# A change to a kernel

A Trainium2 kernel in raw Bass. Each change is traced through the code before it is run; then its result is given, and at the end why.

## The inputs

From the reference program:

~~~python
D_MODEL = 1024
BATCH = 1
SEQ = 512
DEPTH = 1
CHUNK = 64
HEAD_DIM = 64
SWA_Q_HEADS = 8
SWA_KV_HEADS = 2
SWA_WINDOW = 128
WINDOW_CHUNKS = SWA_WINDOW // CHUNK
SWA_BLOCK = 128
FOX_HEADS = 4
SB_HEADS = 4
ATTN_BLOCK = 128
MIX_HEADS = SWA_Q_HEADS + FOX_HEADS + SB_HEADS
MIX_WIDTH = MIX_HEADS * HEAD_DIM
A_Q = SWA_Q_HEADS * HEAD_DIM
A_KV = SWA_KV_HEADS * HEAD_DIM
B_W = FOX_HEADS * HEAD_DIM
C_W = SB_HEADS * HEAD_DIM
IN_SPLITS = (A_Q, A_KV, A_KV, B_W, B_W, B_W, FOX_HEADS, C_W, C_W, C_W)
IN_WIDTH = A_Q + 2 * A_KV + 3 * B_W + FOX_HEADS + 3 * C_W
N_EXPERTS = 32
TOP_K = 4
D_EXPERT = D_MODEL
SWIGLU_LIMIT = 7.0
SWIGLU_ALPHA = 1.702
EXPERT_BLOCK = 256
EPS = 1e-5
kernel_name = "hybrid_chunk_causal_swa_fox_stickbreak_moe"
_drawn_inputs = setup_inputs
def setup_inputs(seed: int = 0) -> dict:
    key = jax.random.key(seed)
    ks = jax.random.split(key, 20)
    nrm = lambda k, shape, s: jax.random.normal(k, shape, jnp.float32) * s
    d = D_MODEL
    return {
        "x": nrm(ks[0], (BATCH, SEQ, d), 1.0),
        "c": nrm(ks[1], (BATCH, d), 1.0),
        "norm1_gain": 1.0 + nrm(ks[2], (DEPTH, d), 0.05),
        "norm2_gain": 1.0 + nrm(ks[3], (DEPTH, d), 0.05),
        "ada_w": nrm(ks[4], (DEPTH, d, 6 * d), 0.5 * d ** -0.5),
        "ada_b": nrm(ks[5], (DEPTH, 6 * d), 0.02),
        "w_in": nrm(ks[6], (DEPTH, d, IN_WIDTH), d ** -0.5),
        "attn_sinks": nrm(ks[7], (DEPTH, SWA_Q_HEADS), 1.0),
        "forget_bias": 1.0 + nrm(ks[8], (DEPTH, FOX_HEADS), 0.5),
        "mix_out_gain": 1.0 + nrm(ks[9], (DEPTH, MIX_WIDTH), 0.05),
        "w_out": nrm(ks[10], (DEPTH, MIX_WIDTH, d), MIX_WIDTH ** -0.5),
        "router_w": nrm(ks[11], (DEPTH, d, N_EXPERTS), d ** -0.5),
        "router_b": nrm(ks[12], (DEPTH, N_EXPERTS), 0.01),
        "expert_w_gate_up": nrm(ks[13], (DEPTH, N_EXPERTS, d, 2 * D_EXPERT), d ** -0.5),
        "expert_b_gate_up": nrm(ks[14], (DEPTH, N_EXPERTS, 2 * D_EXPERT), 0.02),
        "expert_w_down": nrm(ks[15], (DEPTH, N_EXPERTS, D_EXPERT, d), D_EXPERT ** -0.5),
        "expert_b_down": nrm(ks[16], (DEPTH, N_EXPERTS, d), 0.02),
        "final_gain": 1.0 + nrm(ks[17], (d,), 0.05),
    }
def setup_inputs(seed=0):
    import zlib
    import numpy as np
    out = dict(_drawn_inputs(seed))
    spreads = {}
    factors = {'attn_sinks': 64.0,
     'mix_out_gain': 2.738,
     'router_b': 12.698,
     'expert_b_gate_up': 8.0,
     'expert_b_down': 21.518}
    for name, (base, spread) in spreads.items():
        noise = np.random.default_rng([zlib.crc32(name.encode()), seed]).standard_normal(out[name].shape)
        drawn = base * np.exp(spread * noise) if base else spread * noise
        out[name] = __import__('jax').numpy.asarray(drawn.astype(out[name].dtype))
    for name, factor in factors.items():
        out[name] = (out[name] * factor).astype(out[name].dtype)
    return out
~~~

## The kernel

This version passes the check below. Parts that the changes do not touch are left out, as marked.

~~~python
from contextlib import ExitStack
import concourse.bass as bass
from concourse import mybir
F32 = mybir.dt.float32
F32R = mybir.dt.float32r
I32 = mybir.dt.int32
U32 = mybir.dt.uint32
ALU = mybir.AluOpType
ACT = mybir.ActivationFunctionType
AX = mybir.AxisListType
P = 128
SEQ, D = 512, 1024
NT, NK = SEQ // P, D // P
HD = 64
CW = 512
SWA_Q, SWA_KV, FOX, SB = 8, 2, 4, 4
HEADS = SWA_Q + FOX + SB
NE, TOPK = 32, 4
MAX_PASSES = NE + (SEQ * TOPK - NE) // P
NP_TAB = MAX_PASSES + 1
AB = 3
LIMIT, ALPHA, EPS = 7.0, 1.702, 1e-5
NEG = -1e30
QSCALE = HD ** -0.5
SLOTS = 6
KQ = 2
SPLITS = 8
GU_CHUNKS, DN_CHUNKS = 2 * D // CW, D // CW
CHUNKS = GU_CHUNKS + DN_CHUNKS
UPC = NK // KQ
UNITS = CHUNKS * UPC
POOL_Q = 1
USEMS = 8
UTURNS = UNITS // USEMS
LEAD = 2
C_QA, C_KA, C_VA = 0, 512, 640
C_QF, C_KF, C_VF, C_FL = 768, 1024, 1280, 1536
C_QS, C_KS, C_VS = 1540, 1796, 2052
KB = 1024
def build_program(nc, x, c, norm1_gain, norm2_gain, ada_w, ada_b, w_in, attn_sinks, forget_bias,
                  mix_out_gain, w_out, router_w, router_b, w_gu, b_gu, w_dn, b_dn, final_gain, out):
    ctx = ExitStack()
    with ctx:
        base = (nc.sbuf_base + 31) // 32 * 32
        def at(name, shape, dt, offset):
            return nc.alloc_sbuf_tensor_at(name, shape, dt, offset=base + offset)
        ring = at("ring", [P, SLOTS, NK, CW], F32, 0)
        cursor = [96 * KB]
        def small(name, shape, dt):
            size = 4
            for s in shape[1:]:
                size *= s
            t = at(name, shape, dt, cursor[0])
            cursor[0] += (size + 31) // 32 * 32
            return t
        ident = small("ident", [P, P], F32)
        ones = small("ones", [P, P], F32)
        tok_id = small("tok_id", [P, NT], F32)
# ... lines 59 to 61 left out
        etab = small("etab", [P, NP_TAB], F32)
        etab_i = small("etab_i", [P, NP_TAB], I32)
        iota_p = small("iota_p", [P, NP_TAB], F32)
        iota_e = small("iota_e", [P, NE], F32)
        ybase = small("ybase", [P, NP_TAB], F32)
# ... lines 67 to 128 left out
        assert base + tail + 864 <= nc.sbuf_usable_end
        osq = at("osq", [P, D], F32, R4 + 12 * KB)
        hss = at("hss", [P, NT, HEADS], F32, R4 + 19 * KB + 512)
        gain2 = at("gain2", [P, D], F32, R4 + 8 * KB)
        rw = at("rw", [P, NK, NE], F32, R3 + 32 * KB)
        rb = at("rb", [P, NE], F32, R3 + 33 * KB)
        logit = at("logit", [P, NT, NE], F32, R3 + 33 * KB + 128)
        top = at("top", [P, NT, 8], F32, R3 + 33 * KB + 640)
        topi = at("topi", [P, NT, 8], U32, R3 + 33 * KB + 768)
        topf = at("topf", [P, NT, TOPK], F32, R3 + 33 * KB + 896)
        hot = at("hot", [P, NT, TOPK, NE], F32, R3 + 34 * KB + 128)
        mask = at("mask", [P, NT, NE], F32, R3 + 36 * KB + 128)
        gates_e = at("gates_e", [P, NT, NE], F32, R3 + 36 * KB + 640)
        gsum = at("gsum", [P, NT, 2], F32, R3 + 37 * KB + 128)
        rest = R2
        hot_w = at("hot_w", [P, NT, TOPK, NE], F32, rest)
        count = at("count", [P, NE], F32, rest + 2 * KB)
        nblk = at("nblk", [P, 2, NE], F32, rest + 2 * KB + 128)
        pend = at("pend", [P, NE], F32, rest + 2 * KB + 384)
        start = at("start", [P, NE], F32, rest + 2 * KB + 640)
        from_pass = at("from_pass", [P, NE], F32, rest + 2 * KB + 768)
        pcmp = at("pcmp", [P, NP_TAB, NE], F32, rest + 3 * KB + 256)
        gT = at("gT", [NE, NT, P], F32, rest + 9 * KB + 256)
        bdn = at("bdn", [NE, D], F32, R1 + 8 * KB)
        bgu = at("bgu", [P, CW], F32, R1 + 12 * KB)
        m = [R0]
        def moe(name, shape, dt):
            size = 4
            for s in shape[1:]:
                size *= s
            t = at(name, shape, dt, m[0])
            m[0] += size
            return t
        w_hi = moe("w_hi", [P, SPLITS, KQ, CW], F32R)
        w_lo = moe("w_lo", [P, SPLITS, KQ, CW], F32R)
        aT_hi = moe("aT_hi", [P, NK, P], F32R)
        aT_lo = moe("aT_lo", [P, NK, P], F32R)
        glu = moe("glu", [P, 2, CW // 2], F32)
        lin = moe("lin", [P, 2, CW // 2], F32)
        sig = moe("sig", [P, 2, CW // 2], F32)
        act_out = moe("act_out", [P, 2, CW // 2], F32)
        y_row = moe("y_row", [P, D], F32)
        gate2_row = moe("gate2_row", [P, D], F32)
# ... lines 172 to 186 left out
        bank = [ctx.enter_context(nc.psum_tensor(f"bank{i}", [P, 512], F32)) for i in range(8)]
        y_dram = nc.dram_tensor("y_slots", [SEQ * TOPK + P, D], F32, kind="Internal").ap()
        h2_dram = nc.dram_tensor("h2_rows", [SEQ, D], F32, kind="Internal").ap()
        res_dram = nc.dram_tensor("residual", [NT, P, D], F32, kind="Internal").ap()
        mod_dram = nc.dram_tensor("mod_row_dram", [1, 4 * D], F32, kind="Internal").ap()
        def sem(name):
            return ctx.enter_context(nc.semaphore(name))
        ring_loaded = [sem(f"ring_loaded{i}") for i in range(SLOTS)]
        heads_loaded = sem("heads_loaded")
        (consts, c_in, x_got, mod1_got, small_got, late_got, x_again, bdn_got, bgu_got) = (sem(n) for n in (
            "consts", "c_in", "x_got", "mod1_got", "small_got", "late_got", "x_again", "bdn_got", "bgu_got"))
        dve_chain, act_chain = sem("dve_chain"), sem("act_chain")
        c_sig, rstd_ready = sem("c_sig"), sem("rstd_ready")
        ssq_ready, var_ready, std_ready = sem("ssq_ready"), sem("var_ready"), sem("std_ready")
        ada_done, ada_summed = sem("ada_done"), sem("ada_summed")
        xn_ready, ht_done, ht_read, ht_mod = sem("xn_ready"), sem("ht_done"), sem("ht_read"), sem("ht_mod")
        proj_done, proj_read = sem("proj_done"), sem("proj_read")
        fz_ready, fl_ready, lfb_ready = sem("fz_ready"), sem("fl_ready"), sem("lfb_ready")
        score_done, score_read, max_ready, exp_ready, swa_ready, tri_ready, sb_read, stick_ready = (sem(n) for n in (
            "score_done", "score_read", "max_ready", "exp_ready", "swa_ready", "tri_ready", "sb_read", "stick_ready"))
        lf_ready, head_gain_got = sem("lf_ready"), sem("head_gain_got")
        acc_ready, sum_done, row_ready, row_stored = (sem(n) for n in ("acc_ready", "sum_done", "row_ready", "row_stored"))
        bias_got = [sem(f"bias_got{i}") for i in range(2)]
        pt_done, pt_read, pv_done, o_read_a, o_read_v = (sem(n) for n in ("pt_done", "pt_read", "pv_done", "o_read_a", "o_read_v"))
        hss_ready, hstd_ready, o_norm, ot_done, ot_read = (sem(n) for n in ("hss_ready", "hstd_ready", "o_norm", "ot_done", "ot_read"))
        mix_done, mix_read, x2_ready = sem("mix_done"), sem("mix_read"), sem("x2_ready")
        h2_ready, h2t_done, h2t_read, h2_stored = (sem(n) for n in ("h2_ready", "h2t_done", "h2t_read", "h2_stored"))
        router_done, gate_z, gate_e, gates_ready, mask_ready, rank_done, tables_ready = (sem(n) for n in (
            "router_done", "gate_z", "gate_e", "gates_ready", "mask_ready", "rank_done", "tables_ready"))
        bdn_ready = sem("bdn_ready")
        gt_done, gt_read, gb_done, resid_ready, res_stored, bgu_ready = (sem(n) for n in (
            "gt_done", "gt_read", "gb_done", "resid_ready", "res_stored", "bgu_ready"))
        split_hi = [sem(f"split_hi{i}") for i in range(USEMS)]
        split_lo = [sem(f"split_lo{i}") for i in range(USEMS)]
        unit_used = [sem(f"unit_used{i}") for i in range(USEMS)]
        pick_step, pick_ready, pick_e_ready = sem("pick_step"), sem("pick_ready"), sem("pick_e_ready")
        ids_done, ids_ready, x_rows_got, xt_done, xt_hi_ready, xt_lo_ready = (sem(n) for n in (
            "ids_done", "ids_ready", "x_rows_got", "xt_done", "xt_hi_ready", "xt_lo_ready"))
        glu_ready = sem("glu_ready")
        lin_ready = [sem(f"lin_ready{i}") for i in range(GU_CHUNKS)]
        sig_ready = sem("sig_ready")
        prod_ready = sem("prod_ready")
        act_ready = [sem(f"act_ready{i}") for i in range(GU_CHUNKS)]
        at_done = [sem(f"at_done{i}") for i in range(GU_CHUNKS)]
        at_hi_ready = [sem(f"at_hi_ready{i}") for i in range(GU_CHUNKS)]
        at_lo_ready = [sem(f"at_lo_ready{i}") for i in range(GU_CHUNKS)]
        y_ready = [sem(f"y_ready{i}") for i in range(DN_CHUNKS)]
        y_stored, y_scaled = sem("y_stored"), sem("y_scaled")
        experts_over = sem("experts_over")
        fin_got, acc_step, fin_ss, fin_var, fin_std, fin_ready = (sem(n) for n in (
            "fin_got", "acc_step", "fin_ss", "fin_var", "fin_std", "fin_ready"))
# ... lines 238 to 242 left out
        PROJ = [(0, "T", t * P, qaT[:, t, :], QSCALE) for t in range(4)]
# ... lines 244 to 246 left out
        QK_JOBS = len(PROJ)
# ... lines 248 to 251 left out
        SWA_JOBS = len(PROJ)
# ... lines 253 to 255 left out
        SB_JOBS = len(PROJ)
        PROJ += [(3, "V", (0, 256 + FOX, [n * P]), (vf[:, n, :], flog[:, n, :]), 1.0) for n in range(NT)]
        GATE_JOBS = len(PROJ)
# ... lines 259 to 265 left out
        JOBS_OF = {-1: list(range(QK_JOBS, SWA_JOBS))}
        for j in range(SWA_JOBS, len(PROJ)):
            JOBS_OF.setdefault(j - SWA_JOBS, []).append(j)
        def ada_chunk(i):
            return [(0, CW, ada_v[:, :, i * CW:(i + 1) * CW])]
        STREAM = [(ada_chunk(i), ada_done, i + 1) for i in range(4)]
# ... lines 272 to 292 left out
        def slot_at(g):
            return g % RING0
        def load_done(g, part):
            return heads_loaded if g == proj_chunk[0] and part < 2 else ring_loaded[slot_at(g)]
# ... lines 297 to 302 left out
        EXPERT_SLOTS = [slot_at(G0), slot_at(G0 + 1), slot_at(G0 + 2), SLOTS - 1, slot_at(G0 + 3), slot_at(G0 + 4)]
        EXPERT_FREE = [STREAM[G0 - RING0 + i][1:] for i in range(3)] + [None] + [STREAM[G0 - RING0 + i][1:] for i in (3, 4)]
        def slot_of(ch):
            return EXPERT_SLOTS[ch]
        ADA_STEPS = [(m, k) for m in range(len(ada2_chunk)) for k in range(NK)]
        STEPS_TO = [min(min(3 * (j + 1), 24) + 4 * max(0, j - 9), len(ADA_STEPS)) for j in range(len(PROJ))]
        def ada_chunks_over(j):
            return STEPS_TO[j] // NK if j >= 0 else 0
        load0 = [loads[slot_of(ch)] + 1 for ch in range(CHUNKS)]
        def expert_chunk(e, ch):
            src, n = (w_gu, ch) if ch < GU_CHUNKS else (w_dn, ch - GU_CHUNKS)
            return src[0, bass.ds(e, 1)].rearrange("a (k p) n -> p (a k) n", p=P)[:, :, n * CW:(n + 1) * CW]
        ATT = [("swa", ch, 0) for ch in range(SEQ // HD)]
# ... lines 316 to 319 left out
        NU = len(ATT)
        def tile_at(u, later):
            n, r = divmod(u - later - FOX0, FOX)
            return n if r == FOX - 1 and 0 <= n < NT else None
        def heads_bank(n, half):
            return bank[half] if n == NT - 1 else bank[6 + half]
        def mix_bank(n, half):
            return bank[2 + half] if n == NT - 1 else bank[6 + half]
        GB_BANKS = (4, 5, 0, 2, 3, 1)
        PT2 = SB0 + 10
        N_CONST = 19
        def turns(eng, p):
            return [eng.snap(p * UTURNS + (i + 1)) for i in range(UTURNS + 1)]
        def pt_bank(u):
            return bank[2] if u < PT2 else bank[2 + u % 2]
        block = ctx.enter_context(nc.Block())
        @block.sync
        def _(sp):
# ... lines 338 to 343 left out
            for ch in range(CHUNKS):
# ... lines 345 to 348 left out
                sp.dma_start(ring[:, slot_of(ch)], expert_chunk(0, ch)).then_inc(ring_loaded[slot_of(ch)], 16)
            sp.wait_ge(tables_ready, 1)
            n_passes = sp.value_load(passes_i[0:1, 0:1], min_val=NE, max_val=MAX_PASSES)
            with sp.Fori(1, n_passes + 1) as p:
# ... lines 353 to 368 left out
        def _(pool):
            g = nc.gpsimd
            g.memset(ident[:], 0.0).then_inc(consts, 1)
            g.memset(ones[:], 1.0).then_inc(consts, 1)
            g.memset(tri_incl[:], 1.0).then_inc(consts, 1)
            g.memset(tri_strict[:], 1.0).then_inc(consts, 1)
# ... lines 375 to 386 left out
            for h in range(2):
                g.iota(alibi[64 * h:64 * h + 64, 3, :], [[-1, P]], base=HD, channel_multiplier=1,
                       allow_small_or_imprecise_dtypes=True).then_inc(consts, 1)
                pool.wait_ge(consts, 12 + h)
            g.iota(tok_id[:], [[P, NT]], base=0, channel_multiplier=1,
                   allow_small_or_imprecise_dtypes=True).then_inc(consts, 1)
            g.iota(slot_iota[:], [[1, P]], base=0, channel_multiplier=0,
                   allow_small_or_imprecise_dtypes=True).then_inc(consts, 1)
            for h in range(4):
                pool.wait_ge(consts, 15 + h)
                g.iota(expert_of_row[32 * h:32 * h + 32, :], [[0, P]], base=0, channel_multiplier=1,
                       allow_small_or_imprecise_dtypes=True).then_inc(consts, 1)
            pool.wait_ge(consts, N_CONST)
            for m in range(len(ada2_chunk)):
# ... lines 401 to 408 left out
            g.iota(iota_e[:], [[1, NE]], base=0, channel_multiplier=0,
                   allow_small_or_imprecise_dtypes=True).then_inc(consts, 1)
            g.iota(iota_p[:], [[1, NP_TAB]], base=0, channel_multiplier=0,
                   allow_small_or_imprecise_dtypes=True).then_inc(consts, 1)
            def fetch_tokens():
                g.indirect_dma_start(
                    out=x_rows[:], out_offset=None, in_=h2_dram, in_offset=bass.IndirectOffsetOnAxis(ap=ids[:, 0:1], axis=0),
                    bounds_check=SEQ - 1, oob_is_err=True).then_inc(x_rows_got, 16)
            def split_low(j):
                ch, q = divmod(j, UPC)
                g.tensor_tensor(w_lo[:, j % SPLITS], ring[:, slot_of(ch), KQ * q:KQ * q + KQ, :],
                                w_hi[:, j % SPLITS].bitcast(F32), ALU.subtract).then_inc(split_lo[j % USEMS], 1)
            pool.wait_ge(h2_stored, 16 * NT)
            pool.wait_ge(ids_ready, 1)
            fetch_tokens()
            pool.wait_ge(tables_ready, 1)
            for ch in range(LEAD):
                pool.wait_ge(split_hi[ch * UPC + POOL_Q], 1)
                split_low(ch * UPC + POOL_Q)
            n_passes = pool.value_load(passes_i[0:1, 0:1], min_val=NE, max_val=MAX_PASSES)
            pool.wait_ge(resid_ready, 2 * NT)
            pool.dma_start(gate2_row[:], mod_dram[:, 3 * D:4 * D].broadcast_to([P, D])).then_inc(y_stored, 16)
            pool.wait_ge(y_stored, 16)
            with pool.Fori(0, n_passes) as p:
# ... lines 433 to 462 left out
            for n in range(NT):
                for k in range(TOPK):
                    g.indirect_dma_start(
                        out=ring[:, n].rearrange("p a b -> p (a b)")[:, k * D:(k + 1) * D], out_offset=None,
                        in_=y_dram[0:SEQ * TOPK, :], in_offset=bass.IndirectOffsetOnAxis(ap=my_slot_i[:, n, k:k + 1], axis=0),
                        bounds_check=SEQ * TOPK - 1, oob_is_err=True).then_inc(y_got[n], 16)
        @block.scalar
        def _(sc):
            a = nc.scalar
            chain = [0]
            def link(ins):
                chain[0] += 1
                ins.then_inc(act_chain, 1)
                sc.wait_ge(act_chain, chain[0])
            sc.dma_start(c_col[:, 0, :], c.rearrange("a (k p) -> p (a k)", p=P), allow_slow_non_contiguous=True).then_inc(c_in, 16)
            xv = x[0].rearrange("(n p) d -> p n d", p=P)
            sc.dma_start(x_in[:], xv).then_inc(x_got, 16)
            sc.dma_start(mod1_b[:], ada_b[:, 0:2 * D].rearrange("a (k p) -> p (a k)", p=P), allow_slow_non_contiguous=True).then_inc(mod1_got, 16)
            sc.dma_start(gain1[:], norm1_gain.rearrange("a (k p) -> p (a k)", p=P), allow_slow_non_contiguous=True).then_inc(mod1_got, 16)
            sc.dma_start(neg_sink[0:64, :], attn_sinks[:, 0:4].broadcast_to([64, 4])).then_inc(small_got, 16)
            sc.dma_start(neg_sink[64:128, :], attn_sinks[:, 4:8].broadcast_to([64, 4])).then_inc(small_got, 16)
# ... lines 484 to 497 left out
            def x_transposed(n):
                for half in range(2):
                    sc.wait_ge(ht_done, 2 * n + half + 1)
                    a.copy(hT[:, 4 * half:4 * half + 4, n * P:(n + 1) * P],
                           bank[4 + 2 * (n % 2) + half][:].rearrange("p (k t) -> p k t", k=4)).then_inc(ht_read, 1)
# ... lines 503 to 507 left out
            def softplus():
                sc.wait_ge(fz_ready, 1)
                link(a.activation(fwork[:], flog[:], ACT.Abs))
                link(a.activation(fwork[:], fwork[:], ACT.Exp, scale=-1.0))
                a.activation(fwork[:], fwork[:], ACT.Ln, bias=1.0).then_inc(fl_ready, 1)
            def transposed(u):
                kind, n, _ = ATT[u]
                rows = HD if (kind, n) == ("swa", 0) else P
                cols = SEQ if kind == "swa" else (n + 1) * P
                sc.wait_ge(pt_done, u + 1)
                if u >= AB:
                    sc.wait_ge(pv_done, u - AB + 1)
                a.copy(probT[0:rows, u % AB, 0:cols], pt_bank(u)[0:rows, 0:cols]).then_inc(pt_read, 1)
            def outputs(u):
                kind, n, h = ATT[u]
                if kind == "swa" and n % 2 == 1:
                    sc.wait_ge(pv_done, u + 1)
                    a.copy(o[:, n // 2, 0:512], bank[4 + (n // 2) % 2][:]).then_inc(o_read_a, 1)
                if kind == "sb" and h == SB - 1:
                    sc.wait_ge(pv_done, u + 1)
                    a.copy(o[:, n, 768:1024], bank[4 + n % 2][:, 0:256]).then_inc(o_read_a, 1)
            def head_sqrt(n):
                sc.wait_ge(hss_ready, n + 1)
                a.activation(hss[:, n, :], hss[:, n, :], ACT.Sqrt).then_inc(hstd_ready, 1)
            def mixed(n, half):
                sc.wait_ge(mix_done, 2 * n + half + 1)
                a.copy(o[:, n, half * CW:(half + 1) * CW], mix_bank(n, half)[:]).then_inc(mix_read, 1)
            def late_loads():
                sc.wait_ge(score_done, NU)
                sc.wait_ge(row_stored, 16 * len(ada2_chunk))
                sc.dma_start(mod2[:], mod_dram.broadcast_to([P, 4 * D])).then_inc(late_got, 16)
                sc.dma_start(rw[:], router_w[0].rearrange("(k p) e -> p k e", p=P)).then_inc(late_got, 16)
                sc.dma_start(rb[:], router_b.broadcast_to([P, NE])).then_inc(late_got, 16)
                sc.dma_start(gain2[:], norm2_gain.broadcast_to([P, D])).then_inc(late_got, 16)
                sc.dma_start(resid[:], xv).then_inc(x_again, 16)
                sc.dma_start(bdn[:], b_dn[0]).then_inc(bdn_got, 16)
                for n in range(4):
                    sc.dma_start(bgu[32 * n:32 * n + 32, :], b_gu[0, :, n * CW:(n + 1) * CW]).then_inc(bgu_got, 16)
# ... lines 546 to 587 left out
            def h2_out(n):
                sc.wait_ge(h2_ready, n + 1)
                sc.dma_start(h2_dram[n * P:(n + 1) * P, :], h2_row[:, n]).then_inc(h2_stored, 16)
                for half in range(2):
                    sc.wait_ge(h2t_done, 2 * n + half + 1)
                    a.copy(h2T[:, 4 * half:4 * half + 4, n * P:(n + 1) * P],
                           bank[4 + 2 * (n % 2) + half][:].rearrange("p (k t) -> p k t", k=4)).then_inc(h2t_read, 1)
            def square_sum(n):
                sc.wait_ge(x2_ready, n + 1)
                if n >= 1:
                    sc.wait_ge(ssq_ready, NT + n)
                a.activation(osq[:], resid[:, n], ACT.Square, accum_out=ssq[:, n:n + 1]).then_inc(ssq_ready, 1)
                sc.wait_ge(var_ready, 2 + n)
                a.activation(rstd[:, n:n + 1], ssq[:, 4 + n:5 + n], ACT.Sqrt).then_inc(std_ready, 1)
# ... lines 602 to 616 left out
            def split_high(j):
                ch, q = divmod(j, UPC)
                a.copy(w_hi[:, j % SPLITS], ring[:, slot_of(ch), KQ * q:KQ * q + KQ, :]).then_inc(split_hi[j % USEMS], 1)
            def tokens_high(value):
                sc.wait_ge(xt_done, value)
                a.copy(xT_hi[:, 0:4], bank[6][:].rearrange("p (k t) -> p k t", k=4))
                a.copy(xT_hi[:, 4:8], bank[7][:].rearrange("p (k t) -> p k t", k=4)).then_inc(xt_hi_ready, 1)
            def act_high(ch, p1, p2):
                sc.wait_ge(at_done[ch], p2 if ch >= 2 else p1)
                half = bank[4 + ch % 2][:, 0:256].rearrange("p (k t) -> p k t", k=2)
                a.copy(aT_hi[:, 2 * ch:2 * ch + 2], half).then_inc(at_hi_ready[ch], 1)
# ... lines 628 to 676 left out
            sc.dma_start(res_f[:], res_dram.rearrange("n p d -> p n d")).then_inc(fin_got, 16)
            sc.dma_start(gain_f[:], final_gain.rearrange("(a d) -> a d", a=1).broadcast_to([P, D])).then_inc(fin_got, 16)
            for n in range(NT):
                sc.wait_ge(acc_step, TOPK * (n + 1))
# ... lines 681 to 690 left out
        def _(ve):
            v = nc.vector
            chain = [0]
            def link(ins):
                chain[0] += 1
                ins.then_inc(dve_chain, 1)
                ve.wait_ge(dve_chain, chain[0])
            def wide(ap, n, m):
                return ap.unsqueeze(2).broadcast_to([P, n, m])
            ve.wait_ge(c_sig, 1)
            link(v.tensor_tensor(c_col[:, 2, :], c_col[:, 0, :], c_col[:, 1, :], ALU.mult))
            def ada_first(i):
                acc_i = ada_acc[:, i % 2]
                ve.wait_ge(ring_loaded[slot_at(i)], ring_value[i])
                if i >= 2:
                    ve.wait_ge(ada_summed, i - 1)
                link(v.tensor_scalar(acc_i, ring[:, slot_at(i), 0, :], c_col[:, 2, 0:1], None, ALU.mult))
                for k in range(1, NK):
                    ins = v.scalar_tensor_tensor(acc_i, ring[:, slot_at(i), k, :], c_col[:, 2, k:k + 1], acc_i, ALU.mult, ALU.add)
                    if k < NK - 1:
                        link(ins)
                ins.then_inc(ada_done, 1)
# ... lines 713 to 750 left out
            def ada_row(m):
                ve.wait_ge(sum_done, m + 1)
                ve.wait_ge(bias_got[m % 2], 16 * (m // 2 + 1))
                v.tensor_tensor(mod_row[:, m % 2], bank[3][0:1, :], mod_row[:, m % 2], ALU.add).then_inc(row_ready, 1)
            def project(j):
# ... lines 756 to 767 left out
                elif kind == "T":
                    v.tensor_scalar(dst, src[:], scale, None, ALU.mult).then_inc(proj_read, 1)
                elif i == 3:
                    link(v.tensor_copy(dst[1], src[:, 256:256 + FOX]))
# ... lines 772 to 776 left out
                if j == GATE_JOBS - 1:
                    ve.wait_ge(proj_read, j + 1)
                    v.tensor_tensor(flog[:], flog[:], fbias[:].unsqueeze(1).broadcast_to([P, NT, FOX]), ALU.add).then_inc(fz_ready, 1)
                if j == GATE_JOBS:
                    ve.wait_ge(fl_ready, 1)
                    v.scalar_tensor_tensor(flog[:], flog[:], 0.0, fwork[:], ALU.min, ALU.subtract).then_inc(lf_ready, 1)
                    ve.wait_ge(lf_ready, 1)
                for m in range(ada_chunks_over(j - 3), ada_chunks_over(j - 2)):
# ... lines 785 to 787 left out
            def repeat_head(h):
                v.tensor_copy(lfb[:, h % 2], wide(flog[:, :, h], NT, P)).then_inc(lfb_ready, 1)
            ve.wait_ge(head_gain_got, 16)
            for j in range(QK_JOBS):
                project(j)
            def swa_normalize(u):
                n, b = ATT[u][1], u % AB
                first = HD if n == 0 else 0
                ve.wait_ge(exp_ready, 5 * (u + 1))
                link(v.tensor_tensor(lrow[:, n, :], lrow[:, n, :], sinkd[:, n, :], ALU.add))
                link(v.reciprocal(lrow[:, n, :], lrow[:, n, :]))
                if u >= AB:
                    ve.wait_ge(pt_done, u - AB + 1)
                v.tensor_tensor(prob[:, b].rearrange("p (t j) -> p t j", t=4)[:, :, first:],
                                soft[:, b].rearrange("p (t j) -> p t j", t=4)[:, :, first:],
                                wide(lrow[:, n, :], 4, P - first), ALU.mult).then_inc(swa_ready, 1)
            def head_norm(n):
                ve.wait_ge(hstd_ready, n + 1)
                link(v.reciprocal(hss[:, n, :], hss[:, n, :]))
                on = o[:, n].rearrange("p (h d) -> p h d", h=HEADS)
                v.tensor_tensor(on, on, wide(hss[:, n, :], HEADS, HD), ALU.mult).then_inc(o_norm, 1)
            def heads_transposed(n):
                for half in range(2):
                    ve.wait_ge(ot_done, 2 * n + half + 1)
                    v.tensor_tensor(oT[:, 4 * half:4 * half + 4, n * P:(n + 1) * P],
                                    heads_bank(n, half)[:].rearrange("p (k t) -> p k t", k=4),
                                    wide(head_gain[:, 4 * half:4 * half + 4], 4, P), ALU.mult).then_inc(ot_read, 1)
            def fox_outputs(u):
                kind, n, h = ATT[u]
                if kind == "fox" and h == FOX - 1:
                    ve.wait_ge(pv_done, u + 1)
                    link(v.reciprocal(lfox[:, n, :], lfox[:, n, :]))
                    v.tensor_tensor(o[:, n, 512:768].rearrange("p (h d) -> p h d", h=FOX),
                                    bank[4 + n % 2][:, 0:256].rearrange("p (h d) -> p h d", h=FOX),
                                    wide(lfox[:, n, :], FOX, HD), ALU.mult).then_inc(o_read_v, 1)
                    ve.wait_ge(o_read_a, NT + n + 1)
                    ve.wait_ge(o_read_v, n + 1)
# ... lines 825 to 827 left out
            for u, (kind, n, h) in enumerate(ATT):
# ... lines 829 to 840 left out
                elif kind == "fox":
# ... lines 842 to 850 left out
                    link(v.tensor_reduce(mtmp[:, 0:1], score[:, b, 0:cols], AX.X, ALU.max))
                    v.tensor_scalar(mrow[:, u, 0:1], mtmp[:, 0:1], -1.0, None, ALU.mult).then_inc(max_ready, 1)
                else:
                    ve.wait_ge(sb_read, u - SB0 + 1)
# ... lines 855 to 893 left out
            def make_pick(dest_col):
                v.tensor_tensor(pick[:], pass_slots[:].unsqueeze(1).broadcast_to([P, NT, P]),
                                dest_col.broadcast_to([P, NT, P]), ALU.is_equal).then_inc(pick_ready, 1)
            def token_ids(value):
                ve.wait_ge(ids_done, value)
                v.tensor_copy(ids[:, 0:1], bank[7][:, 0:1]).then_inc(ids_ready, 1)
# ... lines 900 to 912 left out
            link(v.tensor_copy(topf[:], topi[:, :, 0:TOPK]))
            v.tensor_tensor(gate[:], top[:, :, 0:TOPK], top[:, :, 0:1].broadcast_to([P, NT, TOPK]), ALU.subtract).then_inc(gate_z, 1)
            ve.wait_ge(consts, N_CONST + 2)
            for n in range(NT):
                link(v.tensor_tensor(hot[:, n], iota_e[:].unsqueeze(1).broadcast_to([P, TOPK, NE]), wide(topf[:, n, :], TOPK, NE), ALU.is_equal))
            v.tensor_reduce(mask[:], hot[:].rearrange("p n k e -> p n e k"), AX.X, ALU.add).then_inc(mask_ready, 1)
            ve.wait_ge(gate_e, 1)
            link(v.tensor_reduce(gsum[:, :, 0], gate[:], AX.X, ALU.add))
            link(v.reciprocal(gsum[:, :, 1], gsum[:, :, 0]))
            link(v.tensor_tensor(gate[:], gate[:], gsum[:, :, 1:2].broadcast_to([P, NT, TOPK]), ALU.mult))
            for n in range(NT):
                link(v.tensor_tensor(hot_w[:, n], hot[:, n], wide(gate[:, n, :], TOPK, NE), ALU.mult))
            v.tensor_reduce(gates_e[:], hot_w[:].rearrange("p n k e -> p n e k"), AX.X, ALU.add).then_inc(gates_ready, 1)
            ve.wait_ge(rank_done, 1)
            link(v.tensor_copy(count[:], bank[2][:, 0:NE]))
            ve.wait_ge(gt_done, 1)
            v.tensor_copy(gT[:].rearrange("e n t -> e (n t)"), bank[3][0:NE, :]).then_inc(gt_read, 1)
            link(v.tensor_scalar(nblk[:, 0, :], count[:], float(P), 1.0, ALU.is_gt, ALU.add))
            link(v.scalar_tensor_tensor(nblk[:, 1, :], count[:], 2.0 * P, nblk[:, 0, :], ALU.is_gt, ALU.add))
            link(v.scalar_tensor_tensor(nblk[:, 0, :], count[:], 3.0 * P, nblk[:, 1, :], ALU.is_gt, ALU.add))
            link(v.tensor_tensor_scan(pend[:], ones[:, 0:NE], nblk[:, 0, :], 0.0, ALU.mult, ALU.add))
            link(v.tensor_tensor_scan(start[:], ones[:, 0:NE], count[:], 0.0, ALU.mult, ALU.add))
            link(v.tensor_tensor(start[:], start[:], count[:], ALU.subtract))
            link(v.tensor_tensor(dest[:], start[:].unsqueeze(1).broadcast_to([P, NT, NE]),
                                 bank[1][:, 0:NT * NE].rearrange("p (n e) -> p n e", n=NT), ALU.add))
            link(v.scalar_tensor_tensor(dest[:], dest[:], 1.0, mask[:], ALU.add, ALU.mult))
            link(v.tensor_scalar(dest[:], dest[:], -1.0, None, ALU.add))
            link(v.tensor_copy(pass_slots[:], slot_iota[:]))
            make_pick(dest[:, :, 0:1])
            for n in range(NT):
                link(v.tensor_tensor(hot_w[:, n], hot[:, n], dest[:, n, :].unsqueeze(1).broadcast_to([P, TOPK, NE]), ALU.mult))
            link(v.tensor_reduce(my_slot[:], hot_w[:], AX.X, ALU.add))
            link(v.tensor_copy(my_slot_i[:], my_slot[:]))
            link(v.tensor_tensor(pcmp[:], pend[:].unsqueeze(1).broadcast_to([P, NP_TAB, NE]), wide(iota_p[:], NP_TAB, NE), ALU.is_le))
            token_ids(1)
            link(v.tensor_reduce(etab[:], pcmp[:], AX.X, ALU.add))
            link(v.tensor_scalar(etab[:], etab[:], float(NE - 1), None, ALU.min))
            link(v.tensor_copy(etab_i[:], etab[:]))
            link(v.scalar_tensor_tensor(from_pass[:], nblk[:, 0, :], -float(P), count[:], ALU.mult, ALU.add))
            link(v.tensor_tensor(pcmp[:], pcmp[:], from_pass[:].unsqueeze(1).broadcast_to([P, NP_TAB, NE]), ALU.mult))
            link(v.tensor_reduce(ybase[:], pcmp[:], AX.X, ALU.add))
            link(v.scalar_tensor_tensor(ybase[:], iota_p[:], float(P), ybase[:], ALU.mult, ALU.add))
            link(v.tensor_copy(ybase_i[:], ybase[:]))
            v.tensor_copy(passes_i[:], pend[:, NE - 1:NE]).then_inc(tables_ready, 1)
            for n in range(NT):
                for half in range(2):
                    i = 2 * n + half
                    cs = slice(half * CW, (half + 1) * CW)
                    ve.wait_ge(gb_done, i + 1)
                    v.tensor_tensor(resid[:, n, cs], resid[:, n, cs], bank[GB_BANKS[i % 6]][:], ALU.add).then_inc(resid_ready, 1)
            def split_low(j):
                ch, q = divmod(j, UPC)
                v.tensor_tensor(w_lo[:, j % SPLITS], ring[:, slot_of(ch), KQ * q:KQ * q + KQ, :],
                                w_hi[:, j % SPLITS].bitcast(F32), ALU.subtract).then_inc(split_lo[j % USEMS], 1)
            def tokens_low(value):
                ve.wait_ge(xt_hi_ready, value)
                for half in range(2):
                    low = v.tensor_tensor(xT_lo[:, 4 * half:4 * half + 4], bank[6 + half][:].rearrange("p (k t) -> p k t", k=4),
                                          xT_hi[:, 4 * half:4 * half + 4].bitcast(F32), ALU.subtract)
                low.then_inc(xt_lo_ready, 1)
            def act_low(ch, p1):
                ve.wait_ge(at_hi_ready[ch], p1)
                half = bank[4 + ch % 2][:, 0:256].rearrange("p (k t) -> p k t", k=2)
                v.tensor_tensor(aT_lo[:, 2 * ch:2 * ch + 2], half, aT_hi[:, 2 * ch:2 * ch + 2].bitcast(F32),
                                ALU.subtract).then_inc(at_lo_ready[ch], 1)
# ... lines 978 to 984 left out
            for ch in (2, 3):
                ve.sem_inc(at_lo_ready[ch], 1)
            v.tensor_scalar(pick_e[:], expert_of_row[:], 0.0, None, ALU.is_equal).then_inc(pick_e_ready, 1)
            tokens_low(1)
            for j in range(LEAD * UPC):
# ... lines 990 to 993 left out
            with ve.Fori(0, n_passes) as p:
# ... lines 995 to 997 left out
                ve.wait_ge(ids_done, p1)
                v.tensor_scalar(pass_slots[:], slot_iota[:], ybase[:, bass.ds(p1, 1)], None, ALU.add).then_inc(pick_step, 1)
                ve.wait_ge(pick_step, p1)
                make_pick(dest[:, :, bass.ds(e_next, 1)])
                for ch in range(1, CHUNKS + 1):
                    cc = (ch + LEAD - 1) % CHUNKS
                    if ch <= GU_CHUNKS:
# ... lines 1005 to 1007 left out
                        ve.wait_ge(act_ready[(c0 + 2) % 4], p1)
                        v.tensor_scalar(glu[:, c0 % 2], gu[:, :, 0], LIMIT, None, ALU.min).then_inc(glu_ready, 1)
                        v.tensor_scalar(lin[:, c0 % 2], gu[:, :, 1], 1.0 - LIMIT, 1.0 + LIMIT, ALU.max, ALU.min).then_inc(lin_ready[c0], 1)
                    for q in range(UPC):
                        j = (ch + LEAD - 1) * UPC + q
# ... lines 1013 to 1021 left out
                    if ch == GU_CHUNKS:
                        v.tensor_scalar(pick_e[:], expert_of_row[:], etab[:, bass.ds(p1, 1)], None, ALU.is_equal).then_inc(pick_e_ready, 1)
            ve.wait_ge(fin_got, 32)
            def final_norm(n):
                ve.wait_ge(fin_ss, n + 1)
                v.tensor_scalar(ssq[:, 4 + n:5 + n], ssq[:, n:n + 1], 1.0 / D, EPS, ALU.mult, ALU.add).then_inc(fin_var, 1)
                ve.wait_ge(fin_std, n + 1)
                link(v.reciprocal(rstd[:, n:n + 1], rstd[:, n:n + 1]))
                v.scalar_tensor_tensor(acc[:, n], acc[:, n], rstd[:, n:n + 1], gain_f[:], ALU.mult, ALU.mult).then_inc(fin_ready, 1)
# ... lines 1031 to 1042 left out
        def _(pe):
            t = nc.tensor
            def ada_columns(i):
                pe.wait_ge(ada_done, i + 1)
                for q in range(CW // P):
                    col = i * (CW // P) + q
                    mm = t.matmul(bank[0][:, col:col + 1], ada_acc[:, i % 2, q * P:(q + 1) * P], ones[:, 0:1], start=True, stop=True)
                mm.then_inc(ada_summed, 1)
# ... lines 1051 to 1065 left out
            def ada_sum(m):
                pe.wait_ge(acc_ready, m + 1)
                if m >= 1:
                    pe.wait_ge(row_ready, m)
                t.matmul(bank[3][0:1, :], ones[:, 0:1], ada_acc[:, m % 2], start=True, stop=True).then_inc(sum_done, 1)
            def project(j):
                i, kind, cols, dst, scale = PROJ[j]
# ... lines 1073 to 1188 left out
            def transpose_heads(n):
                pe.wait_ge(o_norm, n + 1)
                if n == NT - 1:
                    pe.wait_ge(score_read, NU)
                elif n >= 1:
                    pe.wait_ge(mix_read, 2 * n)
                for half in range(2):
                    for k in range(4):
                        kk = 4 * half + k
                        mm = t.transpose(heads_bank(n, half)[:, k * P:(k + 1) * P], o[:, n, kk * P:(kk + 1) * P], ident[:])
                    mm.then_inc(ot_done, 1)
            def mix(n, half):
                g = OUT0 + half
                pe.wait_ge(ring_loaded[slot_at(g)], ring_value[g])
                pe.wait_ge(ot_read, 2 * n + 2)
                if n == NT - 1:
                    pe.wait_ge(pt_read, NU)
                for k in range(NK):
                    mm = t.matmul(mix_bank(n, half)[:], oT[:, k, n * P:(n + 1) * P], ring[:, slot_at(g), k, :],
                                  start=(k == 0), stop=(k == NK - 1))
                mm.then_inc(mix_done, 1)
# ... lines 1210 to 1240 left out
            def router(n):
                pe.wait_ge(h2t_read, 2 * n + 2)
                for k in range(NK):
                    mm = t.matmul(bank[0][:, n * NE:(n + 1) * NE], h2T[:, k, n * P:(n + 1) * P], rw[:, k, :],
                                  start=(k == 0), stop=(k == NK - 1))
                if n == NT - 1:
                    mm.then_inc(router_done, 1)
# ... lines 1248 to 1271 left out
            def token_numbers():
                for n in range(NT):
                    mm = t.matmul(bank[7][:, 0:1], pick[:, n, :], tok_id[:, n:n + 1], start=(n == 0), stop=(n == NT - 1))
                mm.then_inc(ids_done, 1)
            def transpose_tokens():
                for k in range(NK):
                    mm = t.transpose(bank[6 + k // 4][:, (k % 4) * P:(k % 4 + 1) * P], x_rows[:, k * P:(k + 1) * P], ident[:])
                mm.then_inc(xt_done, 1)
            def unit(dst, hi, lo, j, turn, first):
                pe.wait_ge(split_lo[j % USEMS], turn[j // USEMS])
                ch, q = divmod(j, UPC)
                for kk in range(KQ):
                    k = KQ * q + kk
                    w1, w2 = w_hi[:, j % SPLITS, kk, :], w_lo[:, j % SPLITS, kk, :]
                    t.matmul(dst[:], hi[:, k, :], w1, start=(first and k == 0), stop=False)
                    t.matmul(dst[:], hi[:, k, :], w2, start=False, stop=False)
                    mm = t.matmul(dst[:], lo[:, k, :], w1, start=False, stop=(k == NK - 1))
                mm.then_inc(unit_used[j % USEMS], 1)
            def act_transpose(ch, value):
                pe.wait_ge(act_ready[ch], value)
                pe.wait_ge(at_lo_ready[(ch + 2) % 4], pass_value[0])
                for m in range(2):
                    mm = t.transpose(bank[4 + ch % 2][:, m * P:(m + 1) * P],
                                     act_out[:, ch % 2, m * P:(m + 1) * P], ident[:])
                mm.then_inc(at_done[ch], 1)
            for ch in (2, 3):
                pe.sem_inc(at_done[ch], 1)
            def gated_bias(i):
                n, half = divmod(i, 2)
                if i >= 6:
                    pe.wait_ge(resid_ready, i - 5)
                t.matmul(bank[GB_BANKS[i % 6]][:], gT[:, n, :], bdn[:, half * CW:(half + 1) * CW], start=True, stop=True).then_inc(gb_done, 1)
            pe.wait_ge(gt_read, 1)
            pe.wait_ge(bdn_ready, 1)
            for i in range(3):
                gated_bias(i)
            pe.wait_ge(pick_ready, 1)
            token_numbers()
            for i in range(3, 6):
                gated_bias(i)
            pe.wait_ge(ids_ready, 1)
            pe.wait_ge(x_rows_got, 16)
            transpose_tokens()
            pe.wait_ge(bgu_ready, 1)
            for i in range(6, 2 * NT):
                gated_bias(i)
            pe.wait_ge(resid_ready, 2 * NT)
            n_passes = pe.value_load(passes_i[0:1, 0:1], min_val=NE, max_val=MAX_PASSES)
            pass_value = [None]
            with pe.Fori(0, n_passes) as p:
                p1, p2 = pe.snap(p + 1), pe.snap(p + 2)
                turn = turns(pe, p)
                pass_value[0] = p1
                rows_got = pe.snap(p * 16 + 32)
                pe.wait_ge(xt_lo_ready, p1)
                pe.wait_ge(pick_e_ready, p1)
                for ch in range(GU_CHUNKS):
                    dst = bank[ch % 2]
                    rows = slice(NE * ch, NE * ch + NE)
                    pe.wait_ge(lin_ready[(ch + 2) % 4], p1)
                    t.matmul(dst[:], pick_e[rows, :], bgu_hi[rows, :], start=True, stop=False)
                    t.matmul(dst[:], pick_e[rows, :], bgu_lo[rows, :], start=False, stop=False)
                    for q in range(UPC):
# ... lines 1335 to 1352 left out
_INS = ['x', 'c', 'norm1_gain', 'norm2_gain', 'ada_w', 'ada_b', 'w_in', 'attn_sinks', 'forget_bias', 'mix_out_gain',
        'w_out', 'router_w', 'router_b', 'expert_w_gate_up', 'expert_b_gate_up', 'expert_w_down', 'expert_b_down',
        'final_gain']
def kernel(**inputs):
# ... lines 1357 to 1362 left out
    for name in _INS:
        a = _np.ascontiguousarray(inputs[name])
        arrays[f"in_{name}_dram"] = a
        args.append(nc.dram_tensor(f"in_{name}_dram", a.shape, _mybir.dt.from_np(a.dtype), kind="ExternalInput").ap())
    args.append(nc.dram_tensor("out_0_dram", (1, SEQ, D), _mybir.dt.float32, kind="ExternalOutput").ap())
# ... lines 1368 to 1371 left out
~~~

## The check

Each version is built for the chip and then run in the instruction-level simulator with its race detector on. The run must end, and the outputs must be finite and agree with the reference within bounds. A version can fail by a data race, a semaphore race, a deadlock, NaN or inf, wrong values, a read of memory that it has not written, or a refusal by the build. The simulator fills memory that was never written with NaN and refuses most reads of bytes that still belong to an earlier tile.

## Change 1, to the kernel above

~~~diff
--- before.py
+++ after.py
@@ -147,7 +147,9 @@
         pend = at("pend", [P, NE], F32, rest + 2 * KB + 384)
         start = at("start", [P, NE], F32, rest + 2 * KB + 640)
         from_pass = at("from_pass", [P, NE], F32, rest + 2 * KB + 768)
-        pcmp = at("pcmp", [P, NP_TAB, NE], F32, rest + 3 * KB + 256)
+        over = at("over", [P, 2, NE], F32, rest + 3 * KB + 256)
+        pass_col = at("pass_col", [P, 2], F32, rest + 3 * KB + 512)
+        pass_diag = at("pass_diag", [P, 2, NP_TAB], F32, rest + 4 * KB)
         gT = at("gT", [NE, NT, P], F32, rest + 9 * KB + 256)
         bdn = at("bdn", [NE, D], F32, R1 + 8 * KB)
         bgu = at("bgu", [P, CW], F32, R1 + 12 * KB)
@@ -213,6 +215,7 @@
         h2_ready, h2t_done, h2t_read, h2_stored = (sem(n) for n in ("h2_ready", "h2t_done", "h2t_read", "h2_stored"))
         router_done, gate_z, gate_e, gates_ready, mask_ready, rank_done, tables_ready = (sem(n) for n in (
             "router_done", "gate_z", "gate_e", "gates_ready", "mask_ready", "rank_done", "tables_ready"))
+        tab_ready, tab_done = sem("tab_ready"), sem("tab_done")
         bdn_ready = sem("bdn_ready")
         gt_done, gt_read, gb_done, resid_ready, res_stored, bgu_ready = (sem(n) for n in (
             "gt_done", "gt_read", "gb_done", "resid_ready", "res_stored", "bgu_ready"))
@@ -939,19 +942,21 @@
             link(v.tensor_scalar(dest[:], dest[:], -1.0, None, ALU.add))
             link(v.tensor_copy(pass_slots[:], slot_iota[:]))
             make_pick(dest[:, :, 0:1])
+            link(v.tensor_scalar(over[:, 0, :], pend[:], tok_id[:, 0:1], None, ALU.is_le))
+            link(v.scalar_tensor_tensor(from_pass[:], nblk[:, 0, :], -float(P), count[:], ALU.mult, ALU.add))
+            link(v.tensor_tensor(over[:, 1, :], over[:, 0, :], from_pass[:], ALU.mult))
+            link(v.tensor_reduce(pass_col[:], over[:], AX.X, ALU.add))
+            v.tensor_tensor(pass_diag[:], ident[:, 0:NP_TAB].unsqueeze(1).broadcast_to([P, 2, NP_TAB]),
+                            wide(pass_col[:], 2, NP_TAB), ALU.mult).then_inc(tab_ready, 1)
             for n in range(NT):
                 link(v.tensor_tensor(hot_w[:, n], hot[:, n], dest[:, n, :].unsqueeze(1).broadcast_to([P, TOPK, NE]), ALU.mult))
+            token_ids(1)
             link(v.tensor_reduce(my_slot[:], hot_w[:], AX.X, ALU.add))
             link(v.tensor_copy(my_slot_i[:], my_slot[:]))
-            link(v.tensor_tensor(pcmp[:], pend[:].unsqueeze(1).broadcast_to([P, NP_TAB, NE]), wide(iota_p[:], NP_TAB, NE), ALU.is_le))
-            token_ids(1)
-            link(v.tensor_reduce(etab[:], pcmp[:], AX.X, ALU.add))
-            link(v.tensor_scalar(etab[:], etab[:], float(NE - 1), None, ALU.min))
+            ve.wait_ge(tab_done, 1)
+            link(v.tensor_scalar(etab[:], bank[7][:, P:P + NP_TAB], float(NE - 1), None, ALU.min))
             link(v.tensor_copy(etab_i[:], etab[:]))
-            link(v.scalar_tensor_tensor(from_pass[:], nblk[:, 0, :], -float(P), count[:], ALU.mult, ALU.add))
-            link(v.tensor_tensor(pcmp[:], pcmp[:], from_pass[:].unsqueeze(1).broadcast_to([P, NP_TAB, NE]), ALU.mult))
-            link(v.tensor_reduce(ybase[:], pcmp[:], AX.X, ALU.add))
-            link(v.scalar_tensor_tensor(ybase[:], iota_p[:], float(P), ybase[:], ALU.mult, ALU.add))
+            link(v.scalar_tensor_tensor(ybase[:], iota_p[:], float(P), bank[7][:, P + NP_TAB:P + 2 * NP_TAB], ALU.mult, ALU.add))
             link(v.tensor_copy(ybase_i[:], ybase[:]))
             v.tensor_copy(passes_i[:], pend[:, NE - 1:NE]).then_inc(tables_ready, 1)
             for n in range(NT):
@@ -1307,9 +1312,13 @@
                 gated_bias(i)
             pe.wait_ge(pick_ready, 1)
             token_numbers()
+            pe.wait_ge(tab_ready, 1)
+            t.matmul(bank[7][:, P:P + 2 * NP_TAB], ones[:], pass_diag[:].rearrange("p a b -> p (a b)"),
+                     start=True, stop=True).then_inc(tab_done, 1)
             for i in range(3, 6):
                 gated_bias(i)
             pe.wait_ge(ids_ready, 1)
+            pe.wait_ge(tables_ready, 1)
             pe.wait_ge(x_rows_got, 16)
             transpose_tokens()
             pe.wait_ge(bgu_ready, 1)
~~~

### Trace

1. Hunks in order.
 - SBUF: `pcmp` goes. `over` [P,2,32], `pass_col` [P,2] and `pass_diag` [P,2,48] arrive in its place.
 - Semaphores: `tab_ready` and `tab_done` are new.
 - Vector: the table work over [P,48,32] is replaced by per-partition work, and `token_ids(1)` moves ahead of the `my_slot` reduction. `etab` and `ybase` now read bank 7, columns 128 to 223.
 - PE: one matmul into bank 7 is added after `token_numbers()`, and `pe.wait_ge(tables_ready, 1)` before `transpose_tokens()`.

2. Sizes. MAX_PASSES = 32 + 2016 // 128 = 47, so NP_TAB = 48. Relative to `rest`, `over` covers 3328 to 3584, `pass_col` 3584 to 3592, and `pass_diag` 4096 to 4480. The old `pcmp` covered 3328 to 9472, where `gT` begins. All three lie inside it, and `from_pass` ends at 2944. There is no overlap.

3. Could another engine reuse those bytes while PE reads `pass_diag`? PE's read ends at `tab_done`, which Vector awaits before its `etab` operation and so before `tables_ready`. The old `pcmp` was also read until shortly before `tables_ready`, after `ids_ready` had already let the token fetch start. A writer released by `ids_ready` therefore already had to avoid this range. The MoE overlays' exact places are left out, but the new lifetime stays inside the old one.

4. Are the values right? `over[:, 0, :]` holds pend[e] <= `tok_id[:, 0:1]`. The iota for `tok_id` has channel multiplier 1, so column 0 on partition p is p. For p = 0 no end is <= 0, since every `nblk` is at least 1, giving sum 0. For p = 47 with 47 passes, all 32 ends qualify, giving 32, clamped later to 31. `over[:, 1, :]` multiplies by `from_pass`, now computed first. The reduction over X gives `pass_col` = (number ended, offset).

5. `pass_diag[p,a,j]` = ident[p,j] * pass_col[p,a]. With `ones[:]` stationary, every output row m holds at column 48a + j the value pass_col[j,a]. The flattened output has 96 columns, 128 to 223, inside the 512-column bank. Columns 128:176 are the counts and 176:224 the offsets, which are the slices read. Each sum has one nonzero small integer, so finite values match the old tables. `pend` is the same on every partition, as the old per-partition tables required.

6. Operand legality. `tok_id[:, 0:1]` is an fp32 pointer scalar. The `etab` operation has one PSUM input. The `ybase` operation has `iota_p` in SBUF and one PSUM operand, within the one-PSUM-input limit of the Trainium skill's PSUM page. The matmul operands are SBUF fp32 and the output is fp32 in one bank. Nothing here is refused.

7. Same-engine dependences. `over`, `from_pass`, the product and the reduction each pass through `link`, so `pass_diag` reads completed data. `pass_diag` carries only `tab_ready`, but its reader is PE, which waits for it. `ident`, `tok_id` and `iota_p` are covered by `ve.wait_ge(consts, N_CONST + 2)`. `my_slot` follows linked `hot_w` writes. Nothing is stale.

8. Is there a wait cycle? Vector raises `pick_ready`, then `tab_ready`, without waiting on PE between the two. PE runs `token_numbers()`, raises `ids_done`, waits on `tab_ready` and raises `tab_done`. Vector passes `ids_done`, then `tab_done`, and raises `tables_ready`. PE reaches its new wait after `gated_bias(3)` to `gated_bias(5)`, which have no `resid_ready` wait. Vector waits for `gb_done` only after `tables_ready`. No cycle forms. Each new semaphore has one increment of 1 and a wait of 1, so no count is ambiguous.

9. Does the second `start=True` in bank 7 damage column 0? The accumulation of four matmuls into `bank[7][:, 0:1]` is over by then in PE order. `start` clears bits, not data, so the token numbers stay. The value survives.

10. Does `transpose_tokens()` overwrite the tables too early? It writes all of banks 6 and 7. The added `pe.wait_ge(tables_ready, 1)` follows both linked table reads, and `ids_ready` covers the column 0 read. That side is closed.

11. What orders Vector's read of column 0 against the new matmul? Vector's order is `pass_diag` with `tab_ready`, four linked `hot_w` products, then `ve.wait_ge(ids_done, value)` and `v.tensor_copy(ids[:, 0:1], bank[7][:, 0:1]).then_inc(ids_ready, 1)`. PE's order is `token_numbers()` with `ids_done`, `pe.wait_ge(tab_ready, 1)`, then the matmul into `bank[7][:, P:P + 2 * NP_TAB]`.
 - Before the matmul PE knows only `tab_ready`, raised before the copy. PE's wait on `ids_ready` comes later, after the matmul and three biases.
 - Before the copy Vector knows only `ids_done`, raised before the matmul. Its `tab_done` wait comes after `token_ids(1)` and two more operations.
 - So neither precedes the other by any semaphore.

12. Do different columns excuse it? Both accesses span partitions 0 to 127 of bank 7. The Trainium skill's PSUM page says a TensorE write and a VectorE read in one bank and quadrant collide even at disjoint columns, and asks for guarding by bank and quadrant. The four `hot_w` products, 128 elements per partition each, give the matmul some time to finish, but they are a delay and not an order. If PE is late in `token_numbers()`, `ids_done` releases the copy just as the matmul starts. The old code had no such pair: after `ids_done`, PE's next bank 7 write was behind `ids_ready`.

13. Remaining places. `gated_bias(3)` to `gated_bias(5)` use banks 2, 3 and 1. Bank 2's `count` read and bank 3's `gT` read precede `gt_read`, and bank 1's `dest` read precedes `pick_ready`. In the pass loop, the later bank 7 use follows the prologue transposes, so the fault is confined to this one pair.

14. Weighing. Values, space, legality and waits all close. The one open item is step 11: an unordered PE write and Vector read of bank 7, likely separated in nominal time but held apart by nothing. If the detector judges by bank and by order, it reports this first; if it compares only bytes or actual overlap, the version would run clean with right tables. The forecast is a data race on bank 7, held with moderate confidence.

Verdict before the run: it fails with a data race (chance of passing: 42 in 100).

### Result

The version failed with a data race.

~~~text
PsumBankConflict: PSUM bank conflict (core 0): DVE READ(bank7) and the earlier PE WRITE(bank7) both use PSUM bank 7, partitions 0-31, and nothing orders them: the earlier instruction is PE instruction #844 and engine DVE is only synchronized with PE instructions through #843.
Prior Instruction I-3568 :  PE Matmult wait:S[tab_ready]>=1 out=[dt.float32@bank7_set+128:[[512, 128], [1, 96]]] in=[dt.float32@pass_diag_138_set:[[96, 128], [1, 96]], dt.float32@ones_51_set:[[128, 128], [1, 128]]] start_tensor_calc=True stop_tensor_calc=True tile_size=(128, 128) tile_position=(0, 0)  update:S[tab_done]++1
Current Instruction I-2178 : DVE TensorCopy wait:S[ids_done]>=1 out=[dt.int32@ids_158_set:[[8, 128], [1, 1]]] in=[dt.float32@bank7_set:[[512, 128], [1, 1]]]  update:S[ids_ready]++1
~~~

## Trying a fix

Step 11 found it: PE #844, waiting on `tab_ready`, is the table matmul; #843, where DVE's knowledge ends through `ids_done`, closes `token_numbers()`. I-2178 is the `ids` copy. The repair can order copy before matmul; a PE wait does so without reordering Vector's table work.

~~~diff
--- before.py
+++ after.py
@@ -1314,4 +1314,5 @@
             token_numbers()
             pe.wait_ge(tab_ready, 1)
+            pe.wait_ge(ids_ready, 1)
             t.matmul(bank[7][:, P:P + 2 * NP_TAB], ones[:], pass_diag[:].rearrange("p a b -> p (a b)"),
                      start=True, stop=True).then_inc(tab_done, 1)
~~~

The copy out of column 0 raises `ids_ready`, so the table matmul now starts after that read, and both table reads remain behind `tab_done`. Vector needs only `ids_done` to reach the copy, so the new wait closes no cycle. No count or space changes. The remaining risk is a second fault hidden by this stop, for instance an overlay in the left-out lines over `pass_diag`; its range inside the old `pcmp` makes that unlikely. Chance of passing: 92 in 100.

The patched version passed the check.

The run confirms that the added wait orders the copy of column 0 before the table matmul; the patched version was not run on a chip. The wait cures the fault. It also holds `gated_bias(3)` to `gated_bias(5)` behind that copy, which they do not need, and makes the later `ids_ready` wait redundant. Moving the matmul directly behind that later wait, ahead of `pe.wait_ge(tables_ready, 1)`, should also do; behind the `tables_ready` wait it would deadlock. Neither was run.

The forecast's "Vector needs only `ids_done`" is false: `ve.wait_ge(gt_done, 1)` and others precede the copy, though none needs the table matmul.

## Why change 1 failed

The deciding rule is the Trainium skill's PSUM page: guard by bank and quadrant, since a TensorE write and a VectorE read collide even at disjoint columns. The check applied the same rule. Before the change, the same copy was protected because PE's next bank 7 write stood behind `pe.wait_ge(ids_ready, 1)`.

On a chip an overlap in time raises `PSUM_COLLISION` and can corrupt the token ids. Whether these two accesses would overlap there is not run.

The trace in hindsight. The forecast was right. Step 11 decided it by listing what each engine knows before its own access, and step 12 added that disjoint columns do not help. The result settles the doubt left in step 14: for two engines in one PSUM bank and quadrant the detector judges by bank and by order, not by bytes or by actual overlap. Step 3 is false where it says that the new lifetime stays inside the old one: `over` is first written right after `make_pick`, before the `hot_w` products, where `pcmp` was first written after `my_slot_i`. This does no harm by the printed lines, since between the two places Vector waited for no other engine. Step 5's "Each sum has one nonzero small integer" should say at most one: by step 4 both sums for column 0 are zero. Step 3 leaned on the left-out overlay places, and step 13's remark on bank 7 in the pass loop rested partly on left-out lines. The trace named no second fault, and none showed. The patched version keeps the SBUF layout, the table arithmetic and the second `start=True` in bank 7, so its pass fits the conclusions of steps 2 and 4 to 10 in the simulator, with step 5 corrected as above. The wait cycle of step 8 had to be judged anew for the added wait, and the run ended without a deadlock.

To carry over. When a new matmul is placed in spare columns of a PSUM bank, find every other engine's access to that bank and quadrant and check that a wait orders it against the matmul. A wait on the earlier matmul's semaphore does not cover a later one issued before the reader has reported back.
